# A change to a kernel

A Trainium2 kernel in raw Bass. Each change is traced through the code before it is run; then its result is given, and at the end why.

## The inputs

From the reference program:

~~~python
D_MODEL = 1024
BATCH = 1
SEQ = 512
DEPTH = 1
GRID_W = 64
CTX_LEN = 256
MIX_WIDTH = D_MODEL
FOURIER_HEAD_DIM = 64
FOURIER_WIDTH = MIX_WIDTH // 4
FOURIER_HEADS = FOURIER_WIDTH // FOURIER_HEAD_DIM
SSD_WIDTH = MIX_WIDTH - FOURIER_WIDTH
SSD_HEAD_DIM = 64
SSD_HEADS = SSD_WIDTH // SSD_HEAD_DIM
SSD_GROUPS = 4
SSD_STATE = 128
GROUP_STATE = SSD_GROUPS * SSD_STATE
CONV_WIDTH = 3
CHUNK = 128
D_FF = 2816
N_MOD = 9
MACARON_WEIGHT = 0.5
EPS = 1e-6
CONV_DIM = GROUP_STATE + SSD_WIDTH + GROUP_STATE
PROJ_WIDTH = FOURIER_WIDTH + SSD_WIDTH + CONV_DIM + 2 * SSD_HEADS
DEPTH_2 = 2
HEAD_DIM = 64
BLOCK = 128
ROPE_THETA = 10000.0
FOX_HEADS = 8
DSA_HEADS = 8
IDX_HEADS = 4
IDX_DIM = 64
DSA_TOPK_MAX = 256
RET_HEADS = 8
SWA_Q_HEADS = 8
SWA_KV_HEADS = 2
SWA_WINDOW = 128
N_BRANCH = 4
BRANCH_WIDTH = 8 * HEAD_DIM
N_IN = sum(COL_SIZES)
_drawn_inputs = setup_inputs
def setup_inputs(seed=0):
    out = dict(first_inputs(seed))
    for name, value in second_inputs(seed + 1).items():
        if name != "x":
            out[name + "_2"] = value
    return out
def setup_inputs(seed=0):
    import zlib
    import numpy as np
    out = dict(_drawn_inputs(seed))
    spreads = {}
    factors = {'conv_b': 2.938,
     'd_skip': 3.075,
     'forget_bias_2': 40.416,
     'ret_norm_2': 6.945,
     'attn_sinks_2': 97.107,
     'ffn_norm_2': 3.054,
     'conv_b_2': 5.849,
     'final_norm_2': 21.71}
    for name, (base, spread) in spreads.items():
        noise = np.random.default_rng([zlib.crc32(name.encode()), seed]).standard_normal(out[name].shape)
        drawn = base * np.exp(spread * noise) if base else spread * noise
        out[name] = jnp.asarray(drawn.astype(out[name].dtype))
    for name, factor in factors.items():
        out[name] = (out[name] * factor).astype(out[name].dtype)
    return out
~~~

## The kernel

This version passes the check below. Parts that the changes do not touch are left out, as marked.

~~~python
from contextlib import ExitStack
import numpy as np
import concourse.bass as bass
from concourse import mybir
F32 = mybir.dt.float32
F32R = mybir.dt.float32r
ALU = mybir.AluOpType
ACT = mybir.ActivationFunctionType
AX = mybir.AxisListType
D = 1024
L = 512
LC = 256
FF = 2816
NH = 12
CAP = 1024
NR = 3
NS = 3
Z0, C0, XS0, B0, DT0 = 256, 1024, 1536, 2304, 2816
QA, KA, VA, FA, QB, KB, VB, QI, KI, WI, QC, KC, VC, GC, QD, KD, VD, GT = (
    0, 512, 1024, 1536, 1544, 2056, 2120, 2184, 2440, 2504, 2508, 3020, 3532, 4044, 4556, 5068, 5196, 5324)
def plan():
    s = []
    def fm(key, pieces):
        s.append((key, tuple(pieces), 0, 8, sum(p[3] for p in pieces)))
    def cols(key, name, i, at, n):
        for c in range(0, n, 128):
            fm(key, [(name, i, at + c, 128)])
    def tm(key, pieces):
        n = sum(p[3] for p in pieces)
        if 8 * n <= CAP:
            s.append((key, tuple(pieces), 0, 8, n))
        else:
            s.append((key, tuple(pieces), 0, 4, n))
            s.append((key, tuple(pieces), 4, 4, n))
    def ffn(n, g_name, g_at, u_name, u_at, d_name, i):
        for g in range(2):
            for j in range(11 * g, 11 * g + 11):
                fm(n, [(g_name, i, g_at + 128 * j, 128)])
                fm(n, [(u_name, i, u_at + 128 * j, 128)])
            for m in range(8):
                s.append((n, ((d_name, i, 128 * m, 128),), 11 * g, 6, 128))
                s.append((n, ((d_name, i, 128 * m, 128),), 11 * g + 6, 5, 128))
# ... lines 43 to 54 left out
        def branch(n):
            if n == 0:
                cols("gt", w2, l, GT, 1024)
                after_first()
            for m in range(0, 8, 2):
                if n > 0:
                    cols("gt", w2, l, GT + 1024 * n + 128 * m, 256)
                s.append(("br", (("w_branch_2", (l, n), 128 * m, 256),), 0, 4, 256))
        def after_first():
            cols("qd", w2, l, QD, 512)
            cols("kc", w2, l, KC, 512)
            tm("vc", [(w2, l, VC, 256)])
            tm("vc", [(w2, l, VC + 256, 256)])
# ... lines 68 to 88 left out
def offsets(stream):
    at, where, out = 0, {}, []
    for _, pieces, k0, nk, nc_ in stream:
        k = (pieces, k0, nk)
        if k not in where:
            where[k] = at
            at += 128 * nk * nc_
        out.append(where[k])
    return out, at
PAR = [("ada_b", 72), ("n1pre", 8), ("n1post", 8), ("mpre", 8), ("mpost", 8), ("n2pre", 8), ("n2post", 8),
       ("conv_w", 42), ("conv_b", 14), ("dskip", 12), ("ssdn", 6), ("c", 8), ("cctx", 8),
       ("dtb", 24), ("alog", 24),
       ("an", 16), ("rn", 8), ("fn", 16), ("cw2", 264), ("cb2", 88), ("fin", 8), ("sink", 16), ("fb", 16)]
PAT = {}
_n = 0
for _k, _w in PAR:
    PAT[_k] = _n
    _n += _w
NPAR = _n
CON = [("ident", 128), ("ones", 128), ("blk", 128), ("dc", 128), ("ds", 128),
       ("sf", 900), ("sb", 900), ("cm", 512), ("band", 256), ("mf", 128), ("mb", 128), ("cos", 512), ("sin", 512),
       ("cl", 2048), ("sl", 2048), ("dh", 4096)]
CAT = {}
_n = 0
for _k, _w in CON:
    CAT[_k] = _n
    _n += _w
NCON = _n
NEG = -1e30
def constants():
    c = {}
    p = np.arange(128)[:, None]
    q = np.arange(128)[None, :]
    c["ident"] = (p == q)
    c["ones"] = np.ones((128, 128))
    same = (p // 64 == q // 64)
    c["blk"] = same / 64.0
    pi, qi = p % 64, q % 64
    c["dc"] = same * np.cos(2 * np.pi * ((pi * qi) % 64) / 64.0) / 8.0
    c["ds"] = -1.0 * same * np.sin(2 * np.pi * ((pi * qi) % 64) / 64.0) / 8.0
    j = np.arange(900)[None, :] - 385
    c["sf"] = (j >= p)
    c["sb"] = (j <= p)
    j = np.arange(512)[None, :] - 384
    c["cm"] = np.where(j <= p, 0.0, NEG)
    j = np.arange(256)[None, :]
    c["band"] = np.where((j > p) & (j <= p + 128), 0.0, NEG)
    c["mf"] = np.where(q >= p, 0.0, NEG)
    c["mb"] = np.where(q <= p, 0.0, NEG)
    pos = np.arange(512, dtype=np.float32)[None, :]
    i = (np.arange(128) % 32).astype(np.float32)[:, None]
    inv = (np.float32(1.0) / (np.float32(10000.0) ** (i * np.float32(2.0) / np.float32(64.0)))).astype(np.float32)
    ang = (pos * inv).astype(np.float32).astype(np.float64)
    c["cos"], c["sin"] = np.cos(ang), np.where(pi < 32, -1.0, 1.0) * np.sin(ang)
    l0 = (np.arange(4)[None, :, None] * 128 + np.arange(128)[:, None, None])
    l1 = np.arange(512)[None, None, :]
    a = 2 * np.pi * ((l0 * l1) % 512) / 512.0
    c["cl"] = (np.cos(a) / np.sqrt(512.0)).reshape(128, 2048)
    c["sl"] = (np.sin(a) / np.sqrt(512.0)).reshape(128, 2048)
    lg = np.log(1.0 - 2.0 ** (-5.0 - np.arange(8)))[None, :, None]
    d = (np.arange(512)[None, None, :] - np.arange(128)[:, None, None])
    c["dh"] = np.where(d >= 0, np.exp(np.maximum(d, 0) * lg) * 0.125, 0.0).reshape(128, 4096)
    out = np.empty((128, NCON), np.float32)
    for k, w in CON:
        out[:, CAT[k]:CAT[k] + w] = c[k]
    return out
class Eng:
    def __init__(self, e, sem):
        self.e, self.sem, self.n, self.seen = e, sem, 0, {}
    def wait(self, after):
        for t in flat(after):
            if self.seen.get(t[0].name, 0) < t[1]:
                self.seen[t[0].name] = t[1]
                self.e.wait_ge(t[0], t[1])
    def do(self, fn, after=(), inc=True):
        self.wait(after)
        if not inc:
            fn(self.e)
            return None
        self.n += 1
        fn(self.e).then_inc(self.sem, 1)
        return (self.sem, self.n)
    def now(self):
        return (self.sem, self.n)
def flat(x):
    if x is None:
        return
    if isinstance(x, tuple) and len(x) == 2 and isinstance(x[1], int):
        yield x
        return
    for y in x:
        yield from flat(y)
class Slot:
    def __init__(self, ap):
        self.ap, self._free, self.out = ap, [], False
    def __getitem__(self, i):
        return self.ap[i]
    @property
    def free(self):
        return self._free
    @free.setter
    def free(self, t):
        self._free, self.out = t, False
class Ring:
    def __init__(self, aps):
        self.slots, self.i = [Slot(a) for a in aps], 0
    def take(self):
        for _ in self.slots:
            s = self.slots[self.i % len(self.slots)]
            self.i += 1
            if not s.out:
                s.out = True
                return s
        raise AssertionError("all slots of a ring are held")
def chain(*gens):
    for g in gens:
        yield from g
def program(nc, WS, AW, XT, CT, FW, PR, CN, OUT):
    STREAM = plan()
    OFF, _ = offsets(STREAM)
    ctx = ExitStack()
    names = [0]
    def sbuf(stack, shape, dt=F32):
        names[0] += 1
        return stack.enter_context(nc.sbuf_tensor(f"b{names[0]}", shape, dt))
    with ctx:
        def sem(n):
            return ctx.enter_context(nc.semaphore(n))
        P = Eng(nc.tensor, sem("s_pe"))
        A = Eng(nc.scalar, sem("s_act"))
        V = Eng(nc.vector, sem("s_dve"))
        G = Eng(nc.gpsimd, sem("s_pool"))
        S = Eng(nc.sync, sem("s_sp"))
        ND = 12
        dsem = [sem(f"s_d{i}") for i in range(ND)]
        dcount = [0] * ND
        didx = [0]
        rsem = [sem(f"s_r{i}") for i in range(NR)]
        def dma(eng, out, in_, after=()):
            k = didx[0] % ND
            didx[0] += 1
            eng.wait([after, (dsem[k], dcount[k])] if dcount[k] else after)
            dcount[k] += 16
            eng.e.dma_start(out, in_).then_inc(dsem[k], 16)
            return (dsem[k], dcount[k])
        raw = [sbuf(ctx, [128, CAP]) for _ in range(NR)]
        whi = [sbuf(ctx, [128, CAP], F32R) for _ in range(NS)]
        wlo = [sbuf(ctx, [128, CAP], F32R) for _ in range(NS)]
        X = sbuf(ctx, [128, 8, L])
        HH = sbuf(ctx, [128, 8, L], F32R)
        HL = sbuf(ctx, [128, 8, L], F32R)
        par = sbuf(ctx, [128, NPAR])
        mod = sbuf(ctx, [128, 72, 2])
        gn = sbuf(ctx, [128, 9, 8])
        cc = sbuf(ctx, [128, 8, 2])
        io = sbuf(ctx, [128, 256])
        idr = sbuf(ctx, [128, 12], F32R)
        ident, ones = io[:, 0:128], io[:, 128:256]
        eps = sbuf(ctx, [128, 1])
        T = Ring([sbuf(ctx, [128, 512]) for _ in range(5)])
        TB = Ring([sbuf(ctx, [128, 512]) for _ in range(5)])
        PSt = [ctx.enter_context(nc.psum_tensor(f"ps{i}", [128, 512], F32)) for i in range(8)]
        PS = Ring(PSt[0:6])
        PY = Ring(PSt[6:8])
        def pv(name, i=0, n=1):
            return par[:, PAT[name] + i:PAT[name] + i + n]
        st = {"dma": 0, "split": 0, "use": 0}
        raw_tok, raw_free, split_tok, split_free = {}, [[] for _ in range(NR)], {}, [[] for _ in range(NS)]
        def pump_dma(limit):
            while st["dma"] < min(limit, len(STREAM)):
                c = st["dma"]
                _, _, _, nk, n = STREAM[c]
                k = c % NR
                S.wait(raw_free[k])
                S.e.dma_start(raw[k][:, 0:nk * n],
                              WS[OFF[c]:OFF[c] + 128 * nk * n].rearrange("(p f) -> p f", p=128)).then_inc(rsem[k], 16)
                raw_tok[c] = (rsem[k], 16 * (c // NR + 1))
                st["dma"] += 1
        def pump_split(limit):
            while st["split"] < min(limit, len(STREAM)):
                c = st["split"]
                _, _, _, nk, n = STREAM[c]
                r, k, w = c % NR, c % NS, nk * n
                pump_dma(c + 1)
                a = A.do(lambda e: e.activation(whi[k][:, 0:w], raw[r][:, 0:w], ACT.Copy), [raw_tok[c], split_free[k]])
                v = V.do(lambda e: e.tensor_tensor(wlo[k][:, 0:w], raw[r][:, 0:w], whi[k][:, 0:w].bitcast(F32),
                                                   ALU.subtract), [a])
                raw_free[r] = [a, v]
                split_tok[c] = v
                st["split"] += 1
                pump_dma(c + 1 + NR)
        class W:
            pass
        def next_w(key):
            c = st["use"]
            assert STREAM[c][0] == key, (STREAM[c][0], key)
            st["use"] += 1
            _, _, k0, nk, n = STREAM[c]
            w = W()
            w.n, w.nk, w.k, w.k0 = n, nk, c % NS, k0
            pump_split(c + NS)
            w.tok = split_tok[c]
            w.hi = whi[w.k][:, 0:nk * n].rearrange("p (t n) -> p t n", t=nk)
            w.lo = wlo[w.k][:, 0:nk * n].rearrange("p (t n) -> p t n", t=nk)
            return w
        def done_w(w, tok):
            split_free[w.k] = [tok]
        def barrier():
            t = [e.now() for e in (P, A, V, G) if e.n] + [(dsem[k], dcount[k]) for k in range(ND) if dcount[k]]
            for e in (P, A, V, G):
                e.wait(t)
            return t
        bg = {"gen": None, "rate": 0.0, "due": 0.0}
        def tick(us):
            gen = bg["gen"]
            if gen is None:
                return
            bg["due"] += us * bg["rate"]
            while bg["due"] >= 1.0:
                bg["due"] -= 1.0
                bg["gen"] = None
                next(gen, None)
                bg["gen"] = gen
        def run(fore, back=(), rate=0.0):
            back = iter(back)
            bg.update(gen=back, rate=rate, due=0.0)
            for _ in fore:
                pass
            bg["gen"] = None
            for _ in back:
                pass
        def mm3(ps, ps_free, lhs, rhs, ks, after, first=True, last=True):
            t = None
            for k in ks:
                a = after(k)
                for n, (u, v) in enumerate(((0, 0), (0, 1), (1, 0))):
                    begin, end = first and k == ks[0] and n == 0, k == ks[-1] and n == 2
                    t = P.do(lambda e: e.matmul(ps, lhs(k)[u], rhs(k)[v], start=begin, stop=last and end),
                             [a, ps_free if begin else None], inc=end)
                if k != ks[-1]:
                    tick(3 * ps.shape[-1] / 2400.0)
            tick(3 * ps.shape[-1] / 2400.0)
            return t
        def fm_tile(key, nk, src, rdy, N):
            b, k = PS.take(), 0
            while k < nk:
                w = next_w(key)
                t = mm3(b[:, 0:N], b.free, lambda i: (w.hi[:, i - k, :], w.lo[:, i - k, :]), src,
                        list(range(k, k + w.nk)), lambda i: [w.tok, rdy[i]], k == 0, k + w.nk == nk)
                done_w(w, t)
                k += w.nk
            return b, t
        def lin_fm(key, count, src, rdy, N, evac, nk=8):
            for m in range(count):
                b, t = fm_tile(key, nk, src, rdy, N)
                evac(m, b, t)
                yield
        def lin_tm(key, count, src, rdy, nb, evac):
            for c in range(count):
# ... lines 348 to 361 left out
                yield
        def split(hi, lo, x, after):
            a = A.do(lambda e: e.activation(hi, x, ACT.Copy), after)
            v = V.do(lambda e: e.tensor_tensor(lo, x, hi.bitcast(F32), ALU.subtract), [after, a])
            return [a, v]
        class Norm:
            def __init__(self, N, n=8):
                self.b, self.N, self.n, self.i, self.held = PY.take(), N, n, 0, None
            def add(self, tile, tok):
                q = T.take()
                a = A.do(lambda e: e.activation(q[:, 0:self.N], tile, ACT.Square), [tok, q.free])
                self.flush()
                self.held = (q, a)
            def flush(self):
                if self.held is None:
                    return
                q, a = self.held
                self.held = None
                i = self.i
                self.i += 1
                self.p = P.do(lambda e: e.matmul(self.b[:, 0:self.N], ones, q[:, 0:self.N], start=(i == 0),
                                                 stop=(i == self.n - 1)), [a, c_tok, self.b.free if i == 0 else None])
                q.free = [self.p]
            def finish(self, scale=1.0 / D):
                self.flush()
                s, N = TB.take(), self.N
                a = A.do(lambda e: e.activation(s[:, 0:N], self.b[:, 0:N], ACT.Sqrt, bias=eps[:, :], scale=scale),
                         [self.p, s.free, e_tok])
                self.b.free = [a]
                v = V.do(lambda e: e.reciprocal(s[:, 0:N], s[:, 0:N]), [a])
                return s, v
        def prenorm(tiles, toks, N, gain, shift, free, out, HH, HL):
# ... lines 394 to 398 left out
            for i in range(8):
# ... lines 400 to 404 left out
                else:
                    a = A.do(lambda e: e.activation(HH[:, i, 0:N], q[:, 0:N], ACT.Identity, bias=shift(i)),
                             [v, free, m_tok])
                    v2 = V.do(lambda e: e.scalar_tensor_tensor(
                        HL[:, i, 0:N], q[:, 0:N], shift(i), HH[:, i, 0:N].bitcast(F32), ALU.add, ALU.subtract), [a, v])
                    o = [a, v2]
                q.free = o
                out.append(o)
                if i == 7:
                    r.free = [v]
                yield
        def addnorm(dst, dtoks, tiles, toks, N, gain, nr, out):
            r, t = nr.finish()
            for i in range(8):
                q = T.take()
                v = V.do(lambda e: e.scalar_tensor_tensor(q[:, 0:N], tiles[i], gain(i), r[:, 0:N],
                                                          ALU.mult, ALU.mult), [t, m_tok, toks[i], q.free])
                v2 = V.do(lambda e: e.tensor_tensor(dst[i], dst[i], q[:, 0:N], ALU.add), [v, dtoks[i]])
                q.free = [v2]
                out.append(v2)
                if i == 7:
                    r.free = [v]
                yield
        def src_of(hi, lo, N):
            return lambda k: (hi[:, k, 0:N], lo[:, k, 0:N])
# ... lines 430 to 440 left out
        def ada(ring, blocks):
            pend, todo = [], [(n, kp) for n in blocks for kp in range(4)]
            def load():
                if todo:
                    n, kp = todo.pop(0)
                    s = ring.take()
                    pend.append((n, kp, s, dma(S, s[:, :], AW[4 * n + kp], s.free)))
            for _ in range(len(ring.slots)):
                load()
            while pend:
# ... lines 451 to 459 left out
                if kp == 3:
                    q = T.take()
                    a = A.do(lambda e: e.activation(q[0:2, :], b[0:2, :], ACT.Copy), [p, q.free])
                    b.free = [a]
                    yield
# ... lines 465 to 476 left out
        def gains(i, idx, which, gname, half):
            s = mod[:, 8 * idx:8 * idx + 8, which]
            if half is None:
                f = lambda e: e.scalar_tensor_tensor(gn[:, i, :], s, 1.0, pv(gname, 0, 8), ALU.add, ALU.mult)
            else:
                f = lambda e: e.scalar_tensor_tensor(gn[:, i, :], s, half, pv(gname, 0, 8), ALU.mult, ALU.mult)
            return V.do(f, [mt[idx], d0])
        def shift(idx, which):
            return lambda i: mod[:, 8 * idx + i, which:which + 1]
        def gain(i):
            return lambda t: gn[:, i, t:t + 1]
        def parg(name, at=0):
            return lambda t: pv(name, at + t)
        def ffn(key, ph, Y, ytok, src, rdy, N, conv=None, norm=None):
            hh = sbuf(ph, [128, 11, N], F32R)
            hl = sbuf(ph, [128, 11, N], F32R)
            for g in range(2):
                hr = []
                for j in range(11):
# ... lines 496 to 506 left out
                    else:
                        def taps(bb, tt, o, f):
                            w0, w1, w2 = (pv("cw2", conv * 132 + 44 * r + f) for r in range(3))
                            a = A.do(lambda e: e.activation(o[:, 0:N], bb[:, 0:N], ACT.Identity,
                                                            bias=pv("cb2", conv * 44 + f), scale=w2), [tt, o.free])
                            v = V.do(lambda e: e.scalar_tensor_tensor(o[:, 1:N], bb[:, 0:N - 1], w1, o[:, 1:N],
                                                                      ALU.mult, ALU.add), [a])
                            v = V.do(lambda e: e.scalar_tensor_tensor(o[:, 2:N], bb[:, 0:N - 2], w0, o[:, 2:N],
                                                                      ALU.mult, ALU.add), [v])
                            bb.free = [v]
                            return v
# ... lines 518 to 538 left out
        def tiles_of(t):
            return [t[:, i, :] for i in range(8)]
        def softplus(x, tmp, after):
            ab, u, w, d = tmp
            v = V.do(lambda e: e.tensor_scalar(ab, x, -1.0, None, ALU.mult), after)
# ... lines 544 to 554 left out
            return V.do(lambda e: e.scalar_tensor_tensor(x, x, 0.0, d, ALU.max, ALU.add), [v])
        def conv_silu(out, b, t, ch, N, after):
            w0, w1, w2 = (pv("conv_w", 14 * r + ch) for r in range(3))
            o = T.take()
            a = A.do(lambda e: e.activation(o[:, 0:N], b[:, 0:N], ACT.Identity, bias=pv("conv_b", ch), scale=w1),
                     [t, o.free])
            v = V.do(lambda e: e.scalar_tensor_tensor(o[:, 1:N], b[:, 0:N - 1], w0, o[:, 1:N], ALU.mult, ALU.add), [a])
            v = V.do(lambda e: e.scalar_tensor_tensor(o[:, 0:N - 1], b[:, 1:N], w2, o[:, 0:N - 1], ALU.mult, ALU.add),
                     [v])
            b.free = [v]
            a = A.do(lambda e: e.activation(out, o[:, 0:N], ACT.Silu), [v, after])
            o.free = [a]
            return a
        def turn(dst, src, nb, after):
            b = PS.take()
            for i in range(nb):
                p = P.do(lambda e: e.transpose(b[:, 128 * i:128 * i + 128], src[:, 128 * i:128 * i + 128], ident),
                         [after, b.free if i == 0 else None, c_tok], inc=(i == nb - 1))
            a = A.do(lambda e: e.activation(dst, b[:, 0:128 * nb].rearrange("p (i n) -> p i n", i=nb), ACT.Copy), [p])
            b.free = [a]
            return a, p
        def upto(strip, j, lo, n, ofs=0):
            at = 385 + lo - 128 * j + ofs
            return strip[:, at:at + n]
# ... lines 579 to 588 left out
        CX = sbuf(cstk, [128, 8, LC])
        HC = sbuf(cstk, [128, 8, LC], F32R)
        LW = sbuf(cstk, [128, 8, LC], F32R)
# ... lines 592 to 599 left out
            def side():
                yield from prenorm(cx, [dcx] * 8, LC, gain(6), shift(0, 1), [], rdyc, HC, LW)
                yield from ada(ring, range(4, 18))
# ... lines 603 to 613 left out
            def side():
                yield from addnorm(x, [d2] * 8, tiles_of(yx), ytx, L, gain(1), nx, toks)
                yield from prenorm(x, toks, L, gain(2), shift(3, 0), [P.now()], rdy, HH, HL)
                hold["n"] = Norm(LC)
            class Late:
                def add(self, tile, tok):
                    hold["n"].add(tile, tok)
# ... lines 621 to 642 left out
        with ExitStack() as ph:
# ... lines 644 to 652 left out
            with ExitStack() as p2:
# ... lines 654 to 664 left out
                def fourier():
                    pfree = [None, None]
                    for m in range(2):
# ... lines 668 to 695 left out
                        yield
                def ev_dt(dst, out):
                    def ev(c, tb, b, t):
                        v = V.do(lambda e: e.tensor_tensor(dst[:, tb, :], b[:, 0:24], pv("dtb", 0, 24), ALU.add), [t])
                        b.free = [v]
                        out.append(v)
                    return ev
                def ev_uf(c, tb, b, t):
                    a = A.do(lambda e: e.activation(uf[:, tb, :], b[:, 0:256], ACT.Copy), [t])
                    b.free = [a]
                    ut.append(a)
                def ev_z(m, b, t):
                    zt[m] = A.do(lambda e: e.activation(sz[:, m, :], b[:, :], ACT.Silu), [t])
                    b.free = [zt[m]]
# ... lines 710 to 750 left out
            def ev_c(m, b, t):
                o = T.take()
                a = conv_silu(o[:, 0:LC], b, t, 4 + m, LC, o.free)
                dst = xt[:, :, 128 * m:128 * m + 128] if m < 6 else bt[:, :, 128 * (m - 6):128 * (m - 6) + 128]
                a2, p = turn(dst, o, 2, a)
                o.free = [p]
                tt.append(a2)
            def csums():
# ... lines 759 to 762 left out
                for i in range(2):
                    for d, (strip, js, o) in enumerate(((sb_, range(i, 2), 1), (sf, range(0, i + 1), -1))):
                        js = list(js)
                        b = PS.take()
                        for j in js:
                            p = P.do(lambda e: e.matmul(b[:, 0:12], upto(strip, j, 128 * i, 128, o),
                                                        cda[:, j, 12 * d:12 * d + 12],
                                                        start=(j == js[0]), stop=(j == js[-1])),
                                     [v, b.free if j == js[0] else None])
                        a = A.do(lambda e: e.activation(wg[:, i, 12 * d:12 * d + 12], b[:, 0:12], ACT.Exp), [p])
                        b.free = [a]
                        yield
# ... lines 775 to 778 left out
            for g in range(4):
                for d in range(2):
# ... lines 781 to 790 left out
                    pfree[d] = [p]
                    h0t = A.do(lambda e: e.activation(h0[:, d, g, :], b[:, 0:192], ACT.Copy), [p])
                    b.free = [h0t]
            barrier()
# ... lines 795 to 800 left out
        def ev_x(m, b, t):
            if m < 4:
                ct[m] = conv_silu(cT[:, m, :], b, t, m, L, None)
            elif m < 10:
                o = T.take()
                a = conv_silu(o[:, :], b, t, m, L, o.free)
                xtt[m - 4], p = turn(xt[:, :, 128 * (m - 4):128 * (m - 4) + 128], o, 4, a)
                o.free = [p]
            else:
                btt[m - 10] = conv_silu(bT[:, m - 10, :], b, t, m, L, None)
# ... lines 811 to 814 left out
        def group(g):
            gt_[g] = []
            for i in range(4):
                b = PS.take()
                p = P.do(lambda e: e.matmul(b[:, :], bT[:, g, 128 * i:128 * i + 128], cT[:, g, :],
                                            start=True, stop=True), [btt[g], ct[g], b.free])
                a = A.do(lambda e: e.activation(gg[:, i, :], b[:, :], ACT.Copy), [p, gfree[0]])
                b.free = [a]
                gt_[g].append(a)
        def head(h):
# ... lines 825 to 829 left out
            for d in range(2):
                b = PS.take()
                for n, part in enumerate((arh, arl)):
                    p = P.do(lambda e: e.matmul(b[:, :], idr[0:12, h:h + 1].to_broadcast([12, 128]), part[:, d, :],
                                                start=(n == 0), stop=(n == 1)),
                             [sums_tok["row", d], i_tok, b.free if n == 0 else None], inc=n == 1)
                a = A.do(lambda e: e.activation(ar[:, hp, d, :], b[:, :], ACT.Copy), [p, arfree[hp]])
                b.free = [a]
                art.append(a)
                q = T.take()
                a = A.do(lambda e: e.activation(q[:, :], ar[:, hp, d, :], ACT.Exp), [a, q.free])
                v = V.do(lambda e: e.tensor_tensor(q[:, :], q[:, :], cT[:, g, :], ALU.mult), [a, ct[g]])
                p = P.do(lambda e: e.matmul(yb[64 * hp:64 * hp + 64, :], h0[:, d, g, 64 * r:64 * r + 64], q[:, :],
# ... lines 843 to 845 left out
        def u1(h, i):
# ... lines 847 to 850 left out
            V.do(lambda e: e.scalar_tensor_tensor(dg[:, 0:128], ar[:, hp, 0, lo:hi], acol[:, i, hf:hf + 1], mf,
                                                  ALU.subtract, ALU.add), [art, act_, dm, dg.free])
            v = V.do(lambda e: e.scalar_tensor_tensor(dg[:, 128:256], ar[:, hp, 1, lo:hi], acol[:, i, hb:hb + 1], mb,
                                                      ALU.subtract, ALU.add))
            al = None
            if i > 0:
                al = A.do(lambda e: e.activation(q[:, 0:lo], ar[:, hp, 1, 0:lo], ACT.Exp, bias=nacol[:, i, hb:hb + 1]),
                          [art, act_, q.free])
            if i < 3:
                al = A.do(lambda e: e.activation(q[:, hi:512], ar[:, hp, 0, hi:512], ACT.Exp,
                                                 bias=nacol[:, i, hf:hf + 1]), [art, act_, q.free])
            a = A.do(lambda e: e.activation(dg[:, 256:512], dg[:, 0:256], ACT.Exp), [v])
            arfree[hp] = [a, v]
            state[h, i] = (q, dg, al, a)
# ... lines 865 to 886 left out
        def u3(h, i):
            hp = h % 2
            yb = ybs[h // 2]
            m_, v = state.pop((h, i))
            p = P.do(lambda e: e.matmul(yb[64 * hp:64 * hp + 64, :], xt[:, i, 64 * h:64 * h + 64], m_[:, :],
                                        start=False, stop=(i == 3)), [v, xtt[h // 2]])
            m_.free = [p]
            if hp == 1 and i == 3:
                t = h // 2
                ztoks[t] = V.do(lambda e: e.tensor_tensor(sz[:, t, :], sz[:, t, :], yb[:, :], ALU.mult), [p, zt[t]])
                yb.free = [ztoks[t]]
# ... lines 898 to 913 left out
        for m in range(2):
            rdy[m] = split(HH[:, m, :], HL[:, m, :], fm[:, m, :], [fmt, P.now()])
        for hf_ in range(2):
            sq = []
# ... lines 918 to 923 left out
            for o, seq in enumerate([[(0, 0, 128, 0, 128, True, False), (1, 0, 64, 0, 128, False, True)],
# ... lines 925 to 932 left out
                q1, q2 = T.take(), T.take()
                a = A.do(lambda e: e.activation(q1[:, :], b[:, :], ACT.Sqrt, bias=eps[:, :], scale=1.0 / 192),
                         [p, q1.free])
                b.free = [a]
                v = V.do(lambda e: e.reciprocal(q2[:, :], q1[:, :]), [a, q2.free])
                q1.free = [v]
                ti = 3 * hf_ + o
# ... lines 940 to 948 left out
        with ExitStack() as ph:
            Y, yt = sbuf(ph, [128, 8, L]), [None] * 8
            nr = Norm(L)
            def ev_o(m, b, t):
                yt[m] = A.do(lambda e: e.activation(Y[:, m, :], b[:, :], ACT.Copy), [t])
                b.free = [yt[m]]
                nr.add(Y[:, m, :], yt[m])
# ... lines 956 to 958 left out
            toks = nt
            run(prenorm(x, toks, L, gain(4), shift(6, 0), [P.now()], rdy, HH, HL))
            barrier()
        with ExitStack() as ph:
            Y, yt = sbuf(ph, [128, 8, L]), [None] * 8
            nr = Norm(L)
            run(ffn("ffn2", ph, Y, yt, hsrc, rdy, L, norm=nr))
            nt, rdy = [], []
            run(addnorm(x, toks, tiles_of(Y), yt, L, gain(5), nr, nt))
            toks = nt
            run(prenorm(x, toks, L, parg("an", 0), None, [P.now()], rdy, HH, HL))
            barrier()
        for l in range(2):
            with ExitStack() as ph:
                cs = sbuf(ph, [128, 1024])
                cmb = sbuf(ph, [128, 768])
                blk = sbuf(ph, [128, 128])
                MG = sbuf(ph, [128, 8, L])
                yf = sbuf(ph, [128, 4, L])
                yh = sbuf(ph, [128, 4, L], F32R)
                yl = sbuf(ph, [128, 4, L], F32R)
                Q1, Q2 = sbuf(ph, [128, 4, L]), sbuf(ph, [128, 4, L])
                K1, V1 = sbuf(ph, [128, 4, L]), sbuf(ph, [128, 4, L])
                KB_, VB_ = sbuf(ph, [128, 2, L]), sbuf(ph, [128, 4, 76])
                m8 = [None] + [sbuf(ph, [128, 128 * (j + 1)]) for j in range(1, 4)]
                KD_, VD_ = sbuf(ph, [128, 2, L]), sbuf(ph, [128, 4, 128])
                nFh, nFl = yh[0:8, 0, :], yl[0:8, 0, :]
                wi = sbuf(ph, [128, 4, 4])
                stat = sbuf(ph, [128, 32, 5])
                cos, sin = cs[:, 0:512], cs[:, 512:1024]
                cm, band = cmb[:, 0:512], cmb[:, 512:768]
                dc = [dma(A, cs[:, :], CN[:, CAT["cos"]:CAT["cos"] + 1024]),
                      dma(A, cmb[:, :], CN[:, CAT["cm"]:CAT["cm"] + 768]),
                      dma(A, blk[:, :], CN[:, CAT["blk"]:CAT["blk"] + 128])]
                def rope(dst, toks_, free=None):
                    def ev(m, b, t):
                        q, r = T.take(), T.take()
                        a = A.do(lambda e: e.activation(q[:, :], b[:, :], ACT.Copy), [t, q.free])
                        for k in range(4):
                            o, i = 32 * k, 32 * (k ^ 1)
                            a = A.do(lambda e: e.activation(r[o:o + 32, :], b[i:i + 32, :], ACT.Copy), [r.free])
                        b.free = [a]
                        v = V.do(lambda e: e.tensor_tensor(q[:, :], q[:, :], cos, ALU.mult), [a, dc])
                        v2 = V.do(lambda e: e.tensor_tensor(r[:, :], r[:, :], sin, ALU.mult), [a])
                        v3 = V.do(lambda e: e.tensor_tensor(dst[:, m, :], r[:, :], q[:, :], ALU.add), [v, v2, free])
                        q.free = r.free = [v3]
                        toks_[m] = v3
                    return ev
                def keep(dst, toks_):
                    def ev(m, b, t):
                        toks_[m] = A.do(lambda e: e.activation(dst[:, m, :], b[:, :], ACT.Copy), [t])
                        b.free = [toks_[m]]
                    return ev
                def keep_tm(dst, toks_, w, free=None):
                    def ev(c, tb, b, t):
                        a = A.do(lambda e: e.activation(dst[:, tb, 256 * c:256 * c + w], b[:, 0:w], ACT.Copy),
                                 [t, free])
                        b.free = [a]
                        toks_.append(a)
                    return ev
                def heads(qT, kT, vt, q_tok, k_tok, v_tok, kof, vof, mask, spans, yt, yfree, extra=None, sink=None):
                    units = [(t, j, p_) for t in range(4) for j in range(4) for p_ in range(2)]
                    state, banks = {}, {}
                    def s1(u):
                        t, j, p_ = units[u]
                        h = 2 * t + p_
                        lo, hi = spans(j)
                        n = hi - lo
                        rows = slice(64 * p_, 64 * p_ + 64)
                        b = PS.take()
                        p = P.do(lambda e: e.matmul(b[:, 0:n], qT[rows, t, 128 * j:128 * j + 128],
                                                    kT[rows, kof(h), lo:hi], start=True, stop=(extra is None)),
                                 [q_tok[t], k_tok[kof(h)], b.free], inc=extra is None)
                        if extra is not None:
                            for k, row in enumerate((nFh, nFl)):
                                p = P.do(lambda e: e.matmul(b[:, 0:n], idr[0:8, h:h + 1].to_broadcast([8, 128]),
                                                            row[:, lo:hi], start=False, stop=(k == 1)), [extra],
                                         inc=k == 1)
                        Lg = TB.take()
                        mk, mt_ = mask(j)
                        s = stat[:, u, :]
# ... lines 1040 to 1044 left out
                        else:
                            v = V.do(lambda e: e.tensor_scalar(s[:, 1:2], s[:, 0:1], sink(h), -1.0, ALU.max, ALU.mult),
                                     [v])
                        a = A.do(lambda e: e.activation(Lg[:, 0:n], Lg[:, 0:n], ACT.Exp, bias=s[:, 1:2],
                                                        accum_out=s[:, 2:3]), [v])
                        if sink is not None:
                            a = A.do(lambda e: e.activation(s[:, 3:4], sink(h), ACT.Exp, bias=s[:, 1:2]), [v])
                        state[u] = (Lg, a, n, lo)
                    def s2(u):
# ... lines 1054 to 1056 left out
                        if sink is not None:
                            v = V.do(lambda e: e.tensor_tensor(s[:, 2:3], s[:, 2:3], s[:, 3:4], ALU.add), [a])
                        v = V.do(lambda e: e.reciprocal(s[:, 4:5], s[:, 2:3]), [a, v])
                        v = V.do(lambda e: e.tensor_scalar(Lg[:, 0:n], Lg[:, 0:n], s[:, 4:5], None, ALU.mult), [v])
                        b = PS.take()
# ... lines 1062 to 1066 left out
                        Pt = T.take()
                        a = A.do(lambda e: e.activation(Pt[:, 0:n], b[:, 0:n], ACT.Copy), [p, Pt.free])
                        b.free = [a]
                        state[u] = (Pt, a, n, lo)
                    def s3(u):
# ... lines 1072 to 1085 left out
                        if j == 3 and p_ == 1:
                            yt[t] = A.do(lambda e: e.activation(yf[:, t, :], yb[:, :], ACT.Copy), [p, yfree])
                            yb.free = [yt[t]]
                    for k in range(len(units) + 4):
# ... lines 1090 to 1098 left out
                def select(j):
# ... lines 1100 to 1118 left out
                    v = V.do(lambda e: e.tensor_tensor(sc[:, 128 * j:n], sc[:, 128 * j:n], cm[:, 384:512], ALU.add),
                             [v, dc])
                    v = V.do(lambda e: e.tensor_copy(m8[j][:, 0:n], sc[:, 0:n]), [v])
                    sc.free = [v]
# ... lines 1123 to 1133 left out
                def retention(yt, yfree, D0, D1):
# ... lines 1135 to 1157 left out
                    def c2(u):
                        h, i = units[u]
                        q, v, n = state.pop(u)
                        if i == 0 and h % 2 == 0:
                            banks[h // 2] = PY.take()
                        yb = banks[h // 2]
                        p = P.do(lambda e: e.matmul(yb[64 * (h % 2):64 * (h % 2) + 64, 128 * i:512],
                                                    V1[:, i, 64 * h:64 * h + 64], q[:, 0:n],
                                                    start=(i == 0), stop=(i == 3)), [v, vtt, yb.free])
                        q.free = [p]
                        state["p"] = p
                    def norm(t):
                        yb, p = banks[t], state["p"]
                        r, d = T.take(), T.take()
                        a = A.do(lambda e: e.activation(r[:, :], yb[:, :], ACT.Copy), [p, r.free])
                        yb.free = [a]
                        b = PS.take()
                        p = P.do(lambda e: e.matmul(b[:, :], blk[:, :], r[:, :], start=True, stop=True),
                                 [a, dc, b.free])
                        v = V.do(lambda e: e.tensor_tensor(d[:, :], r[:, :], b[:, :], ALU.subtract), [p, d.free])
                        b.free = [v]
                        a = A.do(lambda e: e.activation(r[:, :], d[:, :], ACT.Square), [v])
                        yield
                        b = PS.take()
                        p = P.do(lambda e: e.matmul(b[:, :], blk[:, :], r[:, :], start=True, stop=True), [a, b.free])
                        a = A.do(lambda e: e.activation(r[:, :], b[:, :], ACT.Sqrt, bias=eps[:, :]), [p])
                        b.free = [a]
                        v = V.do(lambda e: e.reciprocal(r[:, :], r[:, :]), [a])
                        yt[t] = V.do(lambda e: e.scalar_tensor_tensor(yf[:, t, :], d[:, :], pv("rn", 4 * l + t),
                                                                      r[:, :], ALU.mult, ALU.mult), [v, yfree])
                        r.free = d.free = [yt[t]]
                        yield
                    for k in range(len(units) + 3):
                        if k >= 3:
                            c2(k - 3)
                            yield
                        if k < len(units):
                            c1(k)
                            yield
                        if k >= 3 and (k - 3) % 8 == 7:
                            yield from norm((k - 3) // 8)
                def gate(mm):
                    b2, t2 = fm_tile("gt", 8, hsrc, rdy, L)
                    return b2, t2
                def gates_first():
                    for mm in range(8):
                        b2, t2 = gate(mm)
                        mgt[mm] = A.do(lambda e: e.activation(MG[:, mm, :], b2[:, :], ACT.Sigmoid), [t2, nft])
                        b2.free = [mgt[mm]]
                        yield
                def branch(first, yr):
                    for m in range(0, 8, 2):
                        qs = []
                        if not first:
                            for j in range(2):
                                b2, t2 = gate(m + j)
                                q = T.take()
                                a = A.do(lambda e: e.activation(q[:, :], b2[:, :], ACT.Sigmoid), [t2, q.free])
                                b2.free = [a]
                                qs.append((q, a))
                        w = next_w("br")
                        for j in range(2):
                            mm, b = m + j, PS.take()
                            t = mm3(b[:, :], b.free,
                                    lambda k: (w.hi[:, k, 128 * j:128 * j + 128], w.lo[:, k, 128 * j:128 * j + 128]),
                                    lambda k: (yh[:, k, :], yl[:, k, :]), list(range(4)), lambda k: [w.tok, yr[k]])
                            if j == 1:
                                done_w(w, t)
                                y_free[0] = [t]
                            if first:
                                v = V.do(lambda e: e.tensor_tensor(MG[:, mm, :], b[:, :], MG[:, mm, :], ALU.mult),
                                         [mgt[mm], t])
                                b.free = [v]
                            else:
                                q, a = qs[j]
                                v = V.do(lambda e: e.tensor_tensor(q[:, :], b[:, :], q[:, :], ALU.mult), [a, t])
                                b.free = [v]
                                v = V.do(lambda e: e.tensor_tensor(MG[:, mm, :], MG[:, mm, :], q[:, :], ALU.add),
                                         [v, mgt[mm]])
                                q.free = [v]
                            mgt[mm] = v
                            yield
                def take_y(yt):
                    out = [split(yh[:, t, :], yl[:, t, :], yf[:, t, :], [yt[t], y_free[0]]) for t in range(4)]
                    return out, [o for t in out for o in t]
                mgt, m8t, sel_p, y_free = [None] * 8, [None] * 4, [None], [None]
                flat_mg = MG[:, :, :].rearrange("p a b -> p (a b)")
                strip = flat_mg[:, 0:900]
                lf = flat_mg[:, 1024:1056].rearrange("p (a b) -> p a b", a=4)
                tmp = flat_mg[:, 1056:1184].rearrange("p (i a b) -> p i a b", i=4, a=4)
                nF = flat_mg[0:8, 1536:2048]
                dst_ = dma(A, strip, CN[:, CAT["sf"]:CAT["sf"] + 900])
                qit, kt, vtt = [None] * 2, [None] * 2, []
                run(chain(lin_fm("qi", 2, hsrc, rdy, L, rope(Q2, qit)), lin_fm("kbi", 2, hsrc, rdy, L, rope(KB_, kt)),
                          lin_tm("vbwf", 1, hsrc, rdy, 4, keep_tm(VB_, vtt, 76))))
                wit = V.do(lambda e: e.tensor_scalar(wi[:, :, :], VB_[:, :, 64:68], 0.0625, None, ALU.mult), [vtt])
                def forget():
                    for i in range(4):
                        v = V.do(lambda e: e.scalar_tensor_tensor(
                            lf[:, i, :], VB_[:, i, 68:76], -1.0, pv("fb", 8 * l, 8), ALU.mult, ALU.subtract),
                            [vtt])
                    v = softplus(lf[:, :, :], [tmp[:, i, :, :] for i in range(4)], [v])
# ... lines 1260 to 1266 left out
                    b.free = [v]
                    nft.append(split(nFh, nFl, nF, [v]))
                    yield
                nft = []
                qa, ka, va = [None] * 4, [None] * 4, []
                ya, yb_, yc_, yd = [None] * 4, [None] * 4, [None] * 4, [None] * 4
# ... lines 1273 to 1278 left out
                run(chain(lin_fm("qb", 4, hsrc, rdy, L, rope(Q2, qb, sel_p[0])), gates_first()),
                    heads(Q1, K1, V1, qa, ka, va, lambda h: h // 2, lambda h: 64 * h,
                          lambda j: (cm[:, 384 - 128 * j:512], dc), lambda j: (0, 128 * (j + 1)), ya, None,
                          extra=nft), 1.6)
                fr1 = P.now()
                y_free[0] = [fr1]
                yr, yfree = take_y(ya)
                qt, kt2, vtt2 = [None] * 4, [None] * 4, []
                run(chain(lin_fm("qd", 4, hsrc, rdy, L, rope(Q1, qd, fr1)),
                          lin_fm("kc", 4, hsrc, rdy, L, rope(K1, kt2, fr1)),
                          lin_tm("vc", 2, hsrc, rdy, 4, keep_tm(V1, vtt2, 256, fr1)), branch(True, yr)),
                    heads(Q2, KB_, VB_, qb, kt, vtt, lambda h: 1, lambda h: 0,
                          lambda j: (cm[:, 384:512], dc) if j == 0 else (m8[j][:, 0:128 * (j + 1)], m8t[j]),
                          lambda j: (0, 128 * (j + 1)), yb_, yfree), 1.2)
                fr2 = P.now()
                yr, yfree = take_y(yb_)
                run(chain(lin_fm("qc", 4, hsrc, rdy, L, rope(Q2, qt, fr2)), branch(False, yr)),
                    heads(Q1, KD_, VD_, qd, kd, vd_, lambda h: h // 4, lambda h: 64 * (h // 4),
                          lambda j: (cm[:, 384:512], dc) if j == 0 else (band, dc),
                          lambda j: (0, 128) if j == 0 else (128 * j - 128, 128 * j + 128), yd, yfree,
                          sink=lambda h: pv("sink", 8 * l + h)), 1.2)
                fr3 = P.now()
                yr, yfree = take_y(yd)
                kt, vtt = kt2, vtt2
                bfree = [fr2, V.now(), A.now()]
                gtok = [None] * 4
                def ev_g(m, b, t):
                    gtok[m] = A.do(lambda e: e.activation(Q1[:, m, :], b[:, :], ACT.Silu), [t, fr3])
                    b.free = [gtok[m]]
# ... lines 1308 to 1313 left out
                run(branch(False, gtok))
                rdy = [split(HH[:, i, :], HL[:, i, :], MG[:, i, :], [mgt[i], P.now()]) for i in range(8)]
                nt = [None] * 8
                def ev_w(m, b, t):
                    nt[m] = V.do(lambda e: e.tensor_tensor(X[:, m, :], X[:, m, :], b[:, :], ALU.add), [t, toks[m]])
                    b.free = [nt[m]]
                run(lin_fm("wo2", 8, hsrc, rdy, L, ev_w))
                toks, rdy = nt, []
                run(prenorm(x, toks, L, parg("fn", 8 * l), None, [P.now()], rdy, HH, HL))
                barrier()
            with ExitStack() as ph:
# ... lines 1325 to 1328 left out
                if l == 0:
                    rdy = []
                    run(prenorm(x, toks, L, parg("an", 8), None, [P.now()], rdy, HH, HL))
                barrier()
        nr = Norm(L)
# ... lines 1334 to 1346 left out
def kernel(**inputs):
# ... lines 1348 to 1352 left out
    def cols(v, n):
        return v.reshape(n, 128).T
    def rep(v):
        v = v.reshape(1, -1)
        return _np.broadcast_to(v, (128, v.shape[1]))
# ... lines 1358 to 1361 left out
    for (_, pieces, k0, nk, n), at in zip(stream, off):
        if at in done:
            continue
        done.add(at)
        dst = ws[at:at + 128 * nk * n].reshape(128, nk, n)
        c = 0
        for name, i, c0, w in pieces:
            src = g[name][i][128 * k0:128 * (k0 + nk), c0:c0 + w]
            dst[:, :, c:c + w] = src.reshape(nk, 128, w).transpose(1, 0, 2)
            c += w
    par = {
# ... lines 1373 to 1378 left out
        "dtb": rep(g["dt_bias"]), "alog": rep(g["a_log"]),
        "an": cols(g["attn_norm_2"], 16), "rn": cols(g["ret_norm_2"], 8), "fn": cols(g["ffn_norm_2"], 16),
        "cw2": cols(g["conv_w_2"], 264), "cb2": cols(g["conv_b_2"], 88), "fin": cols(g["final_norm_2"], 8),
        "sink": rep(g["attn_sinks_2"]), "fb": rep(g["forget_bias_2"]),
    }
    pr = _np.concatenate([par[k] for k, _ in PAR], axis=1)
    def fm(x):
        x = x.reshape(x.shape[1], 8, 128)
        return _np.ascontiguousarray(x.transpose(2, 1, 0)).reshape(128, -1)
# ... lines 1388 to 1391 left out
    args = [nc.dram_tensor(k, a.shape, _mybir.dt.float32, kind="ExternalInput").ap() for k, a in arrays.items()]
    out = nc.dram_tensor("out_0", (128, 4096), _mybir.dt.float32, kind="ExternalOutput").ap()
# ... lines 1394 to 1398 left out
~~~

## The check

Each version is built for the chip and then run in the instruction-level simulator with its race detector on. The run must end, and the outputs must be finite and agree with the reference within bounds. A version can fail by a data race, a semaphore race, a deadlock, NaN or inf, wrong values, a read of memory that it has not written, or a refusal by the build. The simulator fills memory that was never written with NaN and refuses most reads of bytes that still belong to an earlier tile.

## Change 1, to the kernel above

~~~diff
--- before.py
+++ after.py
@@ -139,7 +139,7 @@
     i = (np.arange(128) % 32).astype(np.float32)[:, None]
     inv = (np.float32(1.0) / (np.float32(10000.0) ** (i * np.float32(2.0) / np.float32(64.0)))).astype(np.float32)
     ang = (pos * inv).astype(np.float32).astype(np.float64)
-    c["cos"], c["sin"] = np.cos(ang), np.where(pi < 32, -1.0, 1.0) * np.sin(ang)
+    c["cos"], c["sin"] = np.cos(ang), np.where(pi < 32, 1.0, -1.0) * np.sin(ang)
     l0 = (np.arange(4)[None, :, None] * 128 + np.arange(128)[:, None, None])
     l1 = np.arange(512)[None, None, :]
     a = 2 * np.pi * ((l0 * l1) % 512) / 512.0
@@ -224,6 +224,8 @@
         dcount = [0] * ND
         didx = [0]
         rsem = [sem(f"s_r{i}") for i in range(NR)]
+        def pool(fn, after):
+            return G.do(fn, [after, G.now()])
         def dma(eng, out, in_, after=()):
             k = didx[0] % ND
             didx[0] += 1
@@ -271,8 +273,8 @@
                 r, k, w = c % NR, c % NS, nk * n
                 pump_dma(c + 1)
                 a = A.do(lambda e: e.activation(whi[k][:, 0:w], raw[r][:, 0:w], ACT.Copy), [raw_tok[c], split_free[k]])
-                v = V.do(lambda e: e.tensor_tensor(wlo[k][:, 0:w], raw[r][:, 0:w], whi[k][:, 0:w].bitcast(F32),
-                                                   ALU.subtract), [a])
+                v = pool(lambda e: e.tensor_tensor(wlo[k][:, 0:w], raw[r][:, 0:w], whi[k][:, 0:w].bitcast(F32),
+                                                   ALU.subtract), [a, raw_tok[c], split_free[k]])
                 raw_free[r] = [a, v]
                 split_tok[c] = v
                 st["split"] += 1
@@ -994,13 +996,13 @@
                     def ev(m, b, t):
                         q, r = T.take(), T.take()
                         a = A.do(lambda e: e.activation(q[:, :], b[:, :], ACT.Copy), [t, q.free])
+                        b.free = [a]
                         for k in range(4):
                             o, i = 32 * k, 32 * (k ^ 1)
-                            a = A.do(lambda e: e.activation(r[o:o + 32, :], b[i:i + 32, :], ACT.Copy), [r.free])
-                        b.free = [a]
-                        v = V.do(lambda e: e.tensor_tensor(q[:, :], q[:, :], cos, ALU.mult), [a, dc])
-                        v2 = V.do(lambda e: e.tensor_tensor(r[:, :], r[:, :], sin, ALU.mult), [a])
-                        v3 = V.do(lambda e: e.tensor_tensor(dst[:, m, :], r[:, :], q[:, :], ALU.add), [v, v2, free])
+                            g = pool(lambda e: e.tensor_tensor(r[o:o + 32, :], q[i:i + 32, :], sin[i:i + 32, :],
+                                                               ALU.mult), [a, r.free, dc])
+                        v = V.do(lambda e: e.tensor_tensor(q[:, :], q[:, :], cos, ALU.mult), [a, dc, g])
+                        v3 = V.do(lambda e: e.tensor_tensor(dst[:, m, :], r[:, :], q[:, :], ALU.add), [v, g, free])
                         q.free = r.free = [v3]
                         toks_[m] = v3
                     return ev
@@ -1202,8 +1204,10 @@
                 def gates_first():
                     for mm in range(8):
                         b2, t2 = gate(mm)
-                        mgt[mm] = A.do(lambda e: e.activation(MG[:, mm, :], b2[:, :], ACT.Sigmoid), [t2, nft])
-                        b2.free = [mgt[mm]]
+                        a = A.do(lambda e: e.activation(MG[:, mm, :], b2[:, :], ACT.Exp, scale=-1.0), [t2, nft])
+                        b2.free = [a]
+                        v = V.do(lambda e: e.tensor_scalar(MG[:, mm, :], MG[:, mm, :], 1.0, None, ALU.add), [a])
+                        mgt[mm] = V.do(lambda e: e.reciprocal(MG[:, mm, :], MG[:, mm, :]), [v])
                         yield
                 def branch(first, yr):
                     for m in range(0, 8, 2):
@@ -1212,8 +1216,10 @@
                             for j in range(2):
                                 b2, t2 = gate(m + j)
                                 q = T.take()
-                                a = A.do(lambda e: e.activation(q[:, :], b2[:, :], ACT.Sigmoid), [t2, q.free])
+                                a = A.do(lambda e: e.activation(q[:, :], b2[:, :], ACT.Exp, scale=-1.0), [t2, q.free])
                                 b2.free = [a]
+                                v = V.do(lambda e: e.tensor_scalar(q[:, :], q[:, :], 1.0, None, ALU.add), [a])
+                                a = V.do(lambda e: e.reciprocal(q[:, :], q[:, :]), [v])
                                 qs.append((q, a))
                         w = next_w("br")
                         for j in range(2):
~~~

### Trace

1. The diff, in order.
- `constants()`: the signs of the `sin` table swap. Rows with `pi < 32` become +, the others −.
- New helper `pool(fn, after)`: runs on `G` and adds `G.now()` to the waits.
- `pump_split`: the `wlo[k]` subtraction moves from `V` to `G`, with `[a, raw_tok[c], split_free[k]]`.
- `rope`: the four ScalarE row copies from PSUM into `r` become four GpSimd multiplies from `q` and `sin`. `b.free=[a]` moves up, and the VectorE multiply of `r` goes.
- `gates_first`: Sigmoid becomes Exp(−x), +1, reciprocal, in place in `MG[:, mm, :]`.
- `branch`: the same, in place in a `T` slot `q`.

2. Sign and row pairing. Is the rotation still the same? Before, with k=0: o=0, i=32, r[0:32]=b[32:64], then times `sin[0:32]`, sign −1. After: r[0:32]=q[32:64]·`sin[32:64]`. In the new table those rows have pi≥32, so sign −1. The angle uses `np.arange(128) % 32`, so rows 0 and 32 share magnitudes. For k=1: o=32, i=0, old sign +1, new `sin[0:32]` sign +1. k=2: o=64, i=96, pi = 32..63, sign −1 against the old −1 at row 64. k=3: o=96, i=64, sign +1 in both. The two sign changes match. The only printed reader of this table is `cs[:, 512:1024]` in `rope`.

3. The helper. On its first call `G.n` is 0 unless G worked earlier, so `G.now()` is (s_pool, 0); `seen.get(...,0) < 0` is false and no wait is emitted. The second call waits s_pool≥1 before the instruction that makes it 2. Every helper operation therefore waits for the completion of the previous G operation. This matters because the Trainium skill's GPSIMD page says that consecutive Pool instructions do not order the eight cores; a wait on the completion semaphore does. Increments are by 1, one at a time, so a wait has one meaning.

4. `pump_split`, chunk c=0: r=0, k=0. `raw_tok[0]` = (s_r0, 16); `split_free[0]` is empty. A writes `whi[0]`; G waits a and s_r0≥16, reads `raw[0]` and `whi[0]`, writes `wlo[0]`. Chunk 3 returns to slot 0: its raw DMA waits `raw_free[0]=[a, v]`, v now being the G token, so both readers are finished. A and G both wait `split_free[0]`, the P token of chunk 0. Can `whi[0]` be overwritten while G of chunk 0 reads it? P waited `w.tok` = that G token, and A waits P. Closed. The last chunk follows the same modular pattern.

5. Does the matmul see `whi` ordered when it waits only on the G token? G waited a before running, so the token's arrival implies that A is finished. `S.wait(raw_free[k])` takes sems of A and G; both are known to `Eng.wait`.

6. Operands of the moved subtraction: `raw`, `whi` and `wlo` are all SBUF, start at partition 0 and have width up to 1024. No PSUM reaches G. The output is F32R and the second input is a bitcast to F32, the same types that the VectorE form used. Is a float32r output from G allowed? The Trainium skill does not say otherwise, and it describes `TENSOR_TENSOR` add on GPSIMD as fp32 work. The value is the small remainder, so rounding it costs little. Some build risk is kept here.

7. `rope`, first trip m=0. q and r are different `T` slots. A writes q from b after t and `q.free`. It is now the only reader of b, so `b.free=[a]` covers the bank. G k=0 waits a, `r.free` and `dc`: q is written, r is free, and the cos/sin DMA has landed. k=1..3 each wait for the prior G. The rows written are 0:32, 32:64, 64:96 and 96:128, so all of r is written before the add.

8. V then multiplies q in place. Could this overwrite rows that G still reads? V waits `[a, dc, g]`, g being the fourth G token. Because of the chain in step 3 that token implies all four. v3 waits v and g, reads q and r, and sets `q.free = r.free = [v3]`. The next user of either slot waits v3, after G. A middle trip, m=2, differs only in slots.

9. Partition legality on G: the inputs `q[i:i+32]` and `sin[i:i+32]` start on the same partition, so the rule about two inputs is met. The output starts at another quadrant, such as inputs 32:64 and output 0:32. The old code made the same shift on ScalarE. The GPSIMD page says that core k works on its own 16 partitions and does not state whether an elementwise output may start elsewhere. Nothing printed forbids it; this stays the main uncertainty.

10. Reuse of `cs`. Later V tokens follow g, so `V.now()` in `bfree` covers the rope reads on G; `barrier()` lists G when `e.n` is non-zero and makes G wait too. The phase end is covered.

11. `gates_first`, mm=0: A waits t2 and `nft` and writes MG row 0. V waits a and adds 1, then waits v and takes the reciprocal. `mgt[0]` is the last V token. The reader in `branch(True)` waits `[mgt[mm], t]`. `b2.free=[a]` is right, as only A reads b2. The same trips hold up to mm=7. 1/(1+exp(−x)) is sigmoid.

12. `branch`, m=0 of a later branch: two `T` slots are held as before; each is rewritten by V after a, and the tuple `(q, a)` holds the reciprocal's token. The product waits `[a, t]`; `q.free=[v]` comes after the MG add. No slot is released earlier than before.

13. Can exp(−x) overflow? It needs x below about −88. The input is normalised and gained by `attn_norm_2`, which is absent from `factors`; the factors 40 and 97 touch `forget_bias_2` and `attn_sinks_2`, not the gates. Logits should be small, though the weight draw is not printed. The skill's exp error of up to 165 ULP is near 1e-5 relative.

14. Deadlock: every new wait names a token made earlier in program order, on `s_pool`, a DMA semaphore or an engine semaphore. No cycle can form. No buffer grows.

15. Left out: bodies of `heads`, `lin_tm`, `retention` and `forget` are partly unseen; the printed lines show no consumer that bypasses the tokens returned.

16. Weighing: no ordering or value fault was found. The riskiest new access is the in-place multiply of q beside GpSimd's reads, closed by `[a, dc, g]` together with `[after, G.now()]`. The remaining doubt is a build refusal of the shifted GpSimd output or the float32r output. The forecast is a pass.

Verdict before the run: it passes the check (chance of passing: 83 in 100).

### Result

The version passed the check.

## Why change 1 passed

A near version failed with a data race:

~~~text
RaceCondition: Serialization hazard (Pool instruction with Q7 core 2 reading SBUF partitions 32-47 then Pool instruction with Q7 core 0 reading SBUF partitions 32-47): the earlier instruction is Pool instruction #278 and engine Pool is only synchronized with Pool instructions through #277 when the current instruction issues; two Q7 cores both reading, or both writing, the same 16 SBUF partitions at the same time can corrupt data and hang the Pool engine (seen on trn2 hardware). Make the Pool engine wait for the earlier instruction's completion before it issues the current one.
Earlier instruction:
[cut]
~~~

From that version to this one:

~~~diff
--- before.py
+++ after.py
@@ -225,4 +225,6 @@
         didx = [0]
         rsem = [sem(f"s_r{i}") for i in range(NR)]
+        def pool(fn, after):
+            return G.do(fn, [after, G.now()])
         def dma(eng, out, in_, after=()):
             k = didx[0] % ND
@@ -272,5 +274,5 @@
                 pump_dma(c + 1)
                 a = A.do(lambda e: e.activation(whi[k][:, 0:w], raw[r][:, 0:w], ACT.Copy), [raw_tok[c], split_free[k]])
-                v = G.do(lambda e: e.tensor_tensor(wlo[k][:, 0:w], raw[r][:, 0:w], whi[k][:, 0:w].bitcast(F32),
+                v = pool(lambda e: e.tensor_tensor(wlo[k][:, 0:w], raw[r][:, 0:w], whi[k][:, 0:w].bitcast(F32),
                                                    ALU.subtract), [a, raw_tok[c], split_free[k]])
                 raw_free[r] = [a, v]
@@ -998,5 +1000,5 @@
                         for k in range(4):
                             o, i = 32 * k, 32 * (k ^ 1)
-                            g = G.do(lambda e: e.tensor_tensor(r[o:o + 32, :], q[i:i + 32, :], sin[i:i + 32, :],
+                            g = pool(lambda e: e.tensor_tensor(r[o:o + 32, :], q[i:i + 32, :], sin[i:i + 32, :],
                                                                ALU.mult), [a, r.free, dc])
                         v = V.do(lambda e: e.tensor_tensor(q[:, :], q[:, :], cos, ALU.mult), [a, dc, g])
~~~

The easiest place to break is the order between GpSimd instructions whose operands start at different partitions. The weight subtraction reads `raw[r][:, 0:w]` from partition 0 over 128 partitions, so Q7 core 2 reads partitions 32-47. The `rope` multiply for k=0 reads `q[i:i + 32, :]` and `sin[i:i + 32, :]` with i=32; counted from that start, core 0 reads 32-47.

The near version issued both with plain `G.do`. The waits of the multiply, `[a, r.free, dc]`, hold no token of the preceding Pool instruction. Its message reports core 2 and then core 0 reading 32-47, with Pool synchronized only through #277 while the earlier instruction is #278. The pair is likely a subtraction followed by the k=0 multiply: a 32-partition `rope` multiply uses only cores 0 and 1, so it cannot be the earlier one.

The rule, from the message, is that two cores must not both read, or both write, the same 16 partitions at once. `return G.do(fn, [after, G.now()])` keeps it: each call waits for the latest Pool count before it issues, from subtraction to multiply, between multiplies, and back to the next subtraction. The simulator run passed; a chip run of either version is not run.

The trace in hindsight. The forecast was right. Step 3 decided it: it showed that every `pool` call waits for the previous Pool completion. It rested on the skill page's stale read of another core's output, while the near run failed on two cores reading the same partitions; the same wait closes both. Step 9 looked at the shifted operands and asked only about legality, so it missed the changed core map and that overlap. The pass settles, for this check, the doubts on the float32r output (step 6), the shifted output (step 9) and exp overflow (step 13). Step 10 leans partly on left-out readers of `bfree`, and step 13 guessed at small logits.

To carry over. When elementwise work moves to GpSimd with operands that start at different partitions, map each operand's Q7 cores from its start partition, and check that a wait or an explicit drain holds each Pool instruction behind the completion of an earlier one if different cores in the two both read, or both write, the same 16 partitions.
